# A change to a kernel

A Trainium2 kernel in raw Bass. Each change is traced through the code before it is run; then its result is given, and at the end why.

## The inputs

From the reference program:

~~~python
D_MODEL = 1024
BATCH = 1
SEQ = 256
DEPTH = 2
N_MIXERS = 2
SB_HEADS = 16
SB_HEAD_DIM = D_MODEL // SB_HEADS
SB_BLOCK = 128
RET_HEADS = 4
RET_QK_DIM = D_MODEL // RET_HEADS
RET_V_DIM = 2 * D_MODEL // RET_HEADS
RET_CHUNK = 128
ROPE_BASE = 10000.0
MLP_HIDDEN = 4 * D_MODEL
RMS_EPS = 1e-6
GN_EPS = 1e-6
N_SB_LAYERS = (DEPTH + N_MIXERS - 1) // N_MIXERS
N_RET_LAYERS = DEPTH // N_MIXERS
F32 = jnp.float32
N_A_LAYERS = DEPTH // 2
N_B_LAYERS = DEPTH - N_A_LAYERS
EPS = 1e-6
NEG_INF = -1e30
ROPE_THETA = 10000.0
GLA_HEADS = 4
GLA_DK = D_MODEL // (2 * GLA_HEADS)
GLA_DV = D_MODEL // GLA_HEADS
GLA_GATE_RANK = 16
GLA_TAU = 16.0
GLA_CHUNK = 64
GLA_IN = 2 * GLA_HEADS * GLA_DK + 2 * GLA_HEADS * GLA_DV + GLA_GATE_RANK
NSA_HEADS = 16
NSA_KV_HEADS = 4
NSA_GROUP = NSA_HEADS // NSA_KV_HEADS
NSA_HEAD_DIM = D_MODEL // NSA_HEADS
CMP_BLOCK = 32
CMP_STRIDE = 16
CMP_HIDDEN = 4 * NSA_HEAD_DIM
SEL_BLOCK = 64
SEL_TOPK = 16
WINDOW = 512
NSA_QCHUNK = 32
FFN_DIM = 2816
def setup_inputs(seed=0):
    out = dict(first_inputs(seed))
    for name, value in second_inputs(seed + 1).items():
        if name != "x":
            out[name + "_2"] = value
    return out
def setup_inputs(seed=0):
    import zlib
    import numpy as np
    out = dict(_drawn_inputs(seed))
    spreads = {}
    factors = {'norm_ffn_2': 3.129,
     'gla_norm_2': 4.837,
     'kv_norm_2': 8.0,
     'cmp_pe_k_2': 64.0,
     'cmp_pe_v_2': 64.0,
     'ffn_conv_b_2': 3.095,
     'norm_final_2': 8.678}
    for name, (base, spread) in spreads.items():
        noise = np.random.default_rng([zlib.crc32(name.encode()), seed]).standard_normal(out[name].shape)
        drawn = base * np.exp(spread * noise) if base else spread * noise
        out[name] = __import__('jax').numpy.asarray(drawn.astype(out[name].dtype))
    for name, factor in factors.items():
        out[name] = (out[name] * factor).astype(out[name].dtype)
    return out
~~~

## The kernel

This version passes the check below. Parts that the changes do not touch are left out, as marked.

~~~python
import numpy as np
import concourse.bass as bass
from concourse import mybir
F32 = mybir.dt.float32
F32R = mybir.dt.float32r
I32 = mybir.dt.int32
ALU = mybir.AluOpType
ACT = mybir.ActivationFunctionType
AX = mybir.AxisListType
T = 256
D = 1024
P = 128
TT = T // P
KT = D // P
PIECE = 2048
RING = 3
EPS = 1e-6
NEG = -1e30
SB_HEADS, RET_HEADS, GLA_HEADS, NSA_HEADS, NSA_KV = 16, 4, 4, 16, 4
# ... lines 20 to 22 left out
CMP = 16
# ... lines 24 to 27 left out
S_BALPHA = S_CONV + 2 * FFN_TILES * 8
S_W2K = S_BALPHA + 4
S_W2V = S_W2K + 2 * P
S_PE = S_W2V + 2 * 64
S_ALPHA = S_PE + 2 * 16
S_ID = S_ALPHA + 512
S_TOTAL = S_ID + P
N_LOW = KT * 16
N_GATE = KT * 48
N_TOTAL = N_LOW + N_GATE + 80
TAB = 1100
# ... lines 39 to 41 left out
C_RCOS, C_RSIN, C_SWAP, C_CAUSAL = 0, T, 2 * T, 2 * T + P
C_CADD = C_CAUSAL + 384
C_CMUL = C_CADD + TT * CMP
C_BD = C_CMUL + TT * CMP
# ... lines 46 to 51 left out
G_NSA = 161
G_END = 212
ARENA = 17408
def build(nc, ws, small, narrow, tables, decay, rows, x_in, out):
    from contextlib import ExitStack
    ctx = ExitStack()
    with ctx:
        def sb(name, shape, dt=F32):
            return ctx.enter_context(nc.sbuf_tensor(name, shape, dt))
        def sem(name):
            return ctx.enter_context(nc.semaphore(name))
# ... lines 63 to 65 left out
        x_hi, x_lo = sb("x_hi", [P, KT, T], F32R), sb("x_lo", [P, KT, T], F32R)
        y_hi, y_lo = sb("y_hi", [P, 12, T], F32R), sb("y_lo", [P, 12, T], F32R)
        n_hi, n_lo = sb("n_hi", [P, N_TOTAL], F32R), sb("n_lo", [P, N_TOTAL], F32R)
        sm = sb("sm", [P, S_TOTAL])
        tab = sb("tab", [P, TAB])
# ... lines 71 to 73 left out
        arena = sb("arena", [P, ARENA])
        ps = ctx.enter_context(nc.psum_tensor("ps", [P, 8, 512], F32))
        ident = sm[:, S_ID:S_ID + P]
# ... lines 77 to 80 left out
        def region(at, *dims):
            n = int(np.prod(dims))
            assert at + n <= ARENA, (at, n)
            v = arena[:, at:at + n]
            if len(dims) == 2:
                v = v.rearrange("p (a b) -> p a b", b=dims[1])
            if len(dims) == 3:
                v = v.rearrange("p (a b c) -> p a b c", b=dims[1], c=dims[2])
            return v
# ... lines 90 to 103 left out
        gl_v, gl_r = region(2048, TT, D), region(4096, TT, D)
        gl_c, gl_x, gl_l = region(6144, 4, T), region(7168, 4, T), region(8192, 4, T)
        gl_w = [region(9216 + 1024 * j, 4, T) for j in range(8)]
        gl_a = [region(8192, 4, P), region(8192 + 512, 4, P)]
        def gl_level(v, j):
            return v.rearrange("p a t -> p (a t)").rearrange("p (b n) -> p b n", n=2 << j)
        gl_across = gl_x[:, 0:2, :].rearrange("p a (b c) -> p (a b) c", c=P)
        gl_low = gl_l[0:16, 0, :]
        ns_raw = region(2048, 2, NSA_KV, T)
# ... lines 113 to 120 stand in the diff
        ns_l = region(7208, 2, 2, 2)
        ns_f = region(7216, 2, 2, 2)
        ns_cm, ns_cl = region(7232, TT, 16), region(7264, TT, 16)
        ns_vbd = region(7296, 2, 8, 64)
        ns_kd = region(8320, 2, NSA_KV, T)
        ns_v = region(10368, TT, 512)
        ns_q, ns_qr = region(11392, KT, T), region(13440, KT, T)
        ns_k, ns_t1 = region(15488, 2, 2, T), region(4608, 2, 2, T)
        ns_p = region(15488, 2, 2, 384)
        ns_cs, ns_cp = region(2048, TT, 16, CMP), region(2560, 4, P)
        ns_pre, ns_gt = region(7296, 2, T), region(7808, T)
        ns_xh = y_hi[:, 0:8, :].rearrange("p a t -> p (a t)")[:, 0:1920].rearrange("p (i l n) -> p i l n", i=2, n=60)
        ns_xl = y_lo[:, 0:8, :].rearrange("p a t -> p (a t)")[:, 0:1920].rearrange("p (i l n) -> p i l n", i=2, n=60)
        ns_xhf, ns_xlf = (y[:, 0:8, :].rearrange("p a t -> p (a t)") for y in (y_hi, y_lo))
        loaded = sem("small_loaded")
        x_loaded = [sem(f"x_loaded{t}") for t in range(TT)]
        half_done = sem("first_token_tile_done")
        tab_in, row_in = sem("tables_loaded"), sem("row_loaded")
        weights_in = [sem(f"weights_in{s}") for s in range(RING)]
        hi_ready, lo_ready = sem("piece_hi"), sem("piece_lo")
        done = sem("piece_done")
        n_ready = sem("narrow_split")
        ss_ready, ms_ready, rstd_ready = sem("sumsq_ready"), sem("meansq_ready"), sem("rstd_ready")
        xs_ready, xt_done = sem("xs_ready"), sem("norm_transposed")
        xT_hi, xT_lo = sem("xT_hi"), sem("xT_lo")
        h_ready = sem("h_ready")
        pow_ready = sem("power_ready")
        act_step, dve_step = sem("act_step"), sem("dve_step")
        stored = sem("stored")
        class Evac:
            def __init__(self, name):
                self.freed = sem(name + "_unit_freed")
        def bank(u):
            return 4 + u % 3
# ... lines 155 to 185 left out
        sb_u, rt_u, gl_u, ns_u = Evac("sb"), Evac("ret"), Evac("gla"), Evac("nsa")
        sbz, sbc, sbe, sbl, sbm = sem("sb_z"), sem("sb_clipped"), sem("sb_exp"), sem("sb_log"), sem("sb_softplus")
        sbs, sbt, sbx, sba, sbo, sbv = (sem("sb_masked"), sem("sb_summed"), sem("sb_weights"), sem("sb_wmasked"),
                                        sem("sb_out"), sem("sb_out_copied"))
        mlp_s = [(sem(f"mlp{i}_freed"), sem(f"mlp{i}_hidden"), sem(f"mlp{i}_hi"), sem(f"mlp{i}_square")) for i in range(2)]
        y_h = sem("sb_out_hi")
        ffn_s = [(sem(f"ffn{i}_freed"), sem(f"ffn{i}_hidden"), sem(f"ffn{i}_base"), sem(f"ffn{i}_tap"),
                  sem(f"ffn{i}_silu"), sem(f"ffn{i}_product"), sem(f"ffn{i}_hi")) for i in range(2)]
        rt_qk, rt_sc, rt_dec, rt_o, rt_of, rt_ms, rt_rs, rt_yr, rt_tr, rt_ya, rt_yd = (
            sem("ret_qk"), sem("ret_scores"), sem("ret_decayed"), sem("ret_o"), sem("ret_o_free"),
            sem("ret_var"), sem("ret_rstd"), sem("ret_y"), sem("ret_transposed"), sem("ret_yT_hi"), sem("ret_yT_lo"))
        gl_pj, gl_x_r, gl_e, gl_lg, gl_df, gl_ex, gl_wr, gl_lv, gl_cp, gl_o, gl_s, gl_m, gl_p, gl_yr, gl_tr, gl_ya, gl_yd, gl_rg = (
            sem("gla_small_proj"), sem("gla_logit"), sem("gla_exp"), sem("gla_log"), sem("gla_diff"), sem("gla_decay"),
            sem("gla_w"), sem("gla_level"), sem("gla_level_copied"), sem("gla_o"), sem("gla_sumsq"), sem("gla_meansq"),
# ... lines 200 to 206 stand in the diff
            sem("nsa_tanh"), sem("nsa_gelu"), sem("nsa_cmp_kv"), sem("nsa_kc"), sem("nsa_vbd"), sem("nsa_roped"))
        ns_kdr, ns_cq, ns_ci, ns_ce, ns_cpr, ns_ct, ns_cc = (
            sem("nsa_kd"), sem("nsa_cmp_scores"), sem("nsa_cmp_shifted"), sem("nsa_cmp_exp"), sem("nsa_cmp_p"),
            sem("nsa_cmp_pT"), sem("nsa_cmp_pT_copied"))
        ns_qk, ns_add, ns_mx, ns_ex, ns_co, ns_pr, ns_tp, ns_tc, ns_o, ns_oa, ns_od = (
            sem("nsa_scores"), sem("nsa_masked"), sem("nsa_max"), sem("nsa_exp"), sem("nsa_coef"), sem("nsa_p"),
            sem("nsa_pT"), sem("nsa_pT_copied"), sem("nsa_o"),
            sem("nsa_oT_hi"), sem("nsa_oT_lo"))
        block = ctx.enter_context(nc.Block())
        @block.sync
        def _(sp):
            for t in range(TT):
                sp.dma_start(h[:, t, :], x_in[t * P:(t + 1) * P, :]).then_inc(x_loaded[t], 16)
            def stream(g, turn=None):
                if turn is not None or g >= RING:
                    sp.wait_ge(lo_ready, plus(g - RING + 1, turn, RING))
                src = ws[g] if turn is None else ws[bass.ds(turn * RING + g, 1), :, :].rearrange("a p n -> p (a n)")
                sp.dma_start(ring[:, g % RING, :], src).then_inc(weights_in[g % RING], 16)
# ... lines 225 to 237 left out
        def _(pool):
# ... lines 239 to 263 left out
            for u in range(8):
                dst = rt_q if u < 4 else rt_k
# ... lines 266 to 269 left out
                gp.tensor_tensor(v[:, 1, :], b[:, 0:T], a[:, T:2 * T], ALU.add).then_inc(rt_qk, 1)
# ... lines 271 to 281 left out
            for j in range(8):
# ... lines 283 to 285 left out
                gp.tensor_tensor(w, w, k, ALU.mult).then_inc(gl_wk, 1)
            pool.wait_ge(row_in, 32)
            for t in range(TT):
                pool.wait_ge(gl_sl, t + 1)
                gp.tensor_tensor(gl_r[:, t, :], gl_r[:, t, :], rowg[:, :], ALU.mult).then_inc(gl_rg, 1)
# ... lines 291 to 295 left out
            def ffn(n):
                freed, ready, base, tap, sl, pr, hh = ffn_s[n]
                st = ffn_h[n]
                def up(c, turn):
                    for u in (2 * c, 2 * c + 1):
                        pool.wait_ge(sl, plus(u + 1, turn, 6))
                        gp.tensor_tensor(prod[:, u % 2, :], silu[:, u % 2, :], conv[:, u % 2, 1, :], ALU.mult)\
                          .then_inc(pr, 1)
                        pool.wait_ge(hh, plus(u + 1, turn, 6))
                        i = 4 * (c % 3) + u % 2
                        gp.tensor_tensor(y_lo[:, i, :], prod[:, u % 2, :], y_hi[:, i, :].bitcast(F32), ALU.subtract)\
                          .then_inc(ready, 1)
                st.run(pool, up, lambda c, turn: None)
            ffn(0)
            norm_power(7)
            pool.wait_ge(tab_in, 80)
# ... lines 312 to 318 stand in the diff
            for it in range(16):
                pool.wait_ge(ns_co, it + 1)
                for t in range(2):
                    v = ns_s[:, it % 3, :, P * t:P * t + P * (t + 1)]
                    f = ns_f[:, it % 2, :, t:t + 1].broadcast_to([P, 2, P * (t + 1)])
                    r = gp.tensor_tensor(v, v, f, ALU.mult)
# ... lines 325 to 329 left out
        def _(pe):
            mm = nc.tensor.matmul
# ... lines 332 to 340 left out
            def x_tiles(n, k):
                if k % 2 == 0:
                    pe.wait_ge(xT_lo, 4 * XT_OF[n] + k // 2 + 1)
            def split(g, turn=None, each=0):
                pe.wait_ge(lo_ready, plus(g + 1, turn, each))
            def mm3(o, lh, ll, rh, rl, start, stop):
                mm(o, lh, rh, start=start, stop=False, skip_group_check=True)
                mm(o, lh, rl, start=False, stop=False, skip_group_check=True)
                return mm(o, ll, rh, start=False, stop=stop, skip_group_check=True)
            def transposed(g, u, freed, first=None, turn=None, each=0, units=0):
                split(g, turn, each)
                if u >= 3:
                    pe.wait_ge(freed, plus(u - 2, turn, units))
                s = g % RING
                for j in range(2):
                    for k in range(KT):
                        if first is not None and j == 0:
                            x_tiles(first, k)
                        c = k * 256 + j * P
                        r = mm3(ps[:, bank(u), j * T:(j + 1) * T], w_hi[:, s, c:c + P], w_lo[:, s, c:c + P],
                                x_hi[:, k, :], x_lo[:, k, :], k == 0, k == KT - 1)
                r.then_inc(done, 1)
            def natural(g, u, freed):
                for e in range(2):
# ... lines 365 to 374 left out
                    r.then_inc(done, 1)
            def accumulate(g, tiles, first, last, turn=None, each=0):
# ... lines 377 to 385 left out
                r.then_inc(done, 1)
# ... lines 387 to 551 left out
            norm(6)
            hidden(6, ffn_h[0], ffn_s[0][0], ffn_s[0][1])
            norm(7)
            for u in range(4):
                transposed(G_NSA + u, u, ns_u.freed, first=7 if u == 0 else None)
# ... lines 557 to 633 stand in the diff
            def ns_qk_(it):
                br, pr = it // 8, it % 8
                if it == 0:
                    pe.wait_ge(ns_kdr, 2)
                    pe.wait_ge(ns_qrr, 4)
# ... lines 639 to 654 left out
            def ns_pv_(it):
                br, pr = it // 8, it % 8
                pe.wait_ge(ns_tc, it + 1)
                for i in range(2):
                    v = ns_v[:, :, br * 256 + (pr // 2) * 64:br * 256 + (pr // 2) * 64 + 64]
                    p_ = ns_p[:, it % 2, i, :]
                    o = ps[64 * i:64 * i + 64, pr // 2, (pr % 2) * T:(pr % 2 + 1) * T]
                    first = br == 0 and pr % 2 == 0
                    mm(o, v[:, 0, :], p_[:, 0:T], start=first, stop=False, skip_group_check=True)
                    r = mm(o[:, P:T], v[:, 1, :], p_[:, T:384], start=False, stop=br == 1, skip_group_check=True)
                return r
            ns_qk_(0)
            ns_qk_(1)
            for it in range(16):
                if it + 2 < 16:
# ... lines 670 to 679 stand in the diff
            for i in range(4):
                accumulate(G_NSA + 14 + i, (2 * i, 2 * i + 1), i == 0, i == 3)
            norm(8)
            hidden(8, ffn_h[1], ffn_s[1][0], ffn_s[1][1])
        @block.scalar
        def _(act):
            A = nc.scalar.activation
            steps = [0]
            act.dma_start(sm[:, :], small).then_inc(loaded, 16)
            act.dma_start(narrow_raw, narrow).then_inc(loaded, 16)
            act.dma_start(tab[:, :], tables[0]).then_inc(tab_in, 16)
            act.dma_start(rowg[:, :], rows[0:1, :].partition_broadcast(P)).then_inc(row_in, 16)
            def link(ins):
                steps[0] += 1
                ins.then_inc(act_step, 1)
                act.wait_ge(act_step, steps[0])
            def sumsq(n):
                for t in range(TT):
# ... lines 698 to 701 left out
                    A(xs[:, t, :], h[:, t, :], ACT.Square, accum_out=ssq[:, t:t + 1]).then_inc(ss_ready, 1)
            def hi(g, turn=None, each=0):
                s = g % RING
                act.wait_ge(weights_in[s], 16 * (g // RING + 1) + (0 if turn is None else turn * (16 * each // RING)))
                A(w_hi[:, s, :], ring[:, s, :], ACT.Copy).then_inc(hi_ready, 1)
            def refill(g, turn=None, each=0):
                if g + RING < G_END:
                    act.wait_ge(done, plus(g + 1, turn, each))
                    hi(g + RING, turn, each)
            def norm_tiles(n):
                i = XT_OF[n]
                for b in range(4):
                    act.wait_ge(xt_done, 4 * i + b + 1)
                    for k in (2 * b, 2 * b + 1):
                        c = S_GAIN + GAIN_OF[n] * KT + k
                        r = A(x_hi[:, k, :], ps[:, 4 + b, (k % 2) * T:(k % 2 + 1) * T], ACT.Copy, scale=sm[:, c:c + 1])
                    r.then_inc(xT_hi, 1)
# ... lines 719 to 722 left out
            def evac(u, g, dst, freed, func=ACT.Copy, scale=1.0, after=None):
                if after is not None:
                    act.wait_ge(freed, after)
                act.wait_ge(done, g + 1)
                A(dst, ps[:, bank(u), :], func, scale=scale).then_inc(freed, 1)
            def mlp(n):
                freed, ready, hh, sq = mlp_s[n]
                st = mlp_h[n]
                def up(c, turn):
                    for u in (2 * c, 2 * c + 1):
                        g = st.up(c) + u % 2
                        act.wait_ge(done, plus(g + 1, turn, st.each))
                        if u >= 2:
                            act.wait_ge(ready, plus(u - 1, turn, 6))
                        A(relu[:, u % 2, :], ps[:, bank(u), :], ACT.Relu).then_inc(freed, 1)
# ... lines 738 to 746 left out
            def ffn(n):
                freed, ready, base, tap, sl, pr, hh = ffn_s[n]
# ... lines 749 to 753 left out
                def up(c, turn):
                    for u in (2 * c, 2 * c + 1):
                        g = st.up(c) + u % 2
                        act.wait_ge(done, plus(g + 1, turn, st.each))
                        if u >= 2:
                            act.wait_ge(ready, plus(u - 1, turn, 6))
                        for e in range(2):
                            r = A(conv[:, u % 2, e, :], ps[:, bank(u), e * T:(e + 1) * T], ACT.Identity,
                                  scale=par(u, 4 + e, turn), bias=par(u, 6 + e, turn))
# ... lines 763 to 765 left out
                        A(silu[:, u % 2, :], conv[:, u % 2, 0, :], ACT.Silu).then_inc(sl, 1)
                        act.wait_ge(pr, plus(u + 1, turn, 6))
# ... lines 768 to 779 left out
            for u in range(8):
                if u == 4:
                    act.wait_ge(n_ready, 2)
                evac(u, G_SB + u, (sb_q if u < 4 else sb_k)[:, 2 * (u % 4):2 * (u % 4) + 2, :], sb_u.freed,
                     scale=0.125 if u < 4 else 1.0)
# ... lines 785 to 827 left out
            for i in range(8):
                act.wait_ge(rt_rs, i // 2 + 1)
                v = rt_g[:, i % 2, (i // 2) * 512:(i // 2 + 1) * 512]
                A(v, v, ACT.Copy, scale=rs8[:, i:i + 1]).then_inc(rt_yr, 1)
            for g in range(10):
                if g < 8:
                    act.wait_ge(rt_tr, g + 1)
                    if g >= 6:
                        act.wait_ge(done, G_RET + 24 + g - 6 + 1)
# ... lines 837 to 843 left out
            act.dma_start(tab[:, :], tables[2]).then_inc(tab_in, 16)
# ... lines 845 to 851 left out
            for u in range(1, 5):
                dst = (gl_q if u < 3 else gl_k)[:, 2 * ((u - 1) % 2):2 * ((u - 1) % 2) + 2, :]
# ... lines 854 to 856 left out
            A(gl_l[:, :, :], gl_l[:, :, :], ACT.Exp).then_inc(gl_e, 1)
            act.wait_ge(gl_e, 1)
            A(gl_l[:, :, :], gl_l[:, :, :], ACT.Ln, bias=1.0).then_inc(gl_lg, 1)
            refill(G_GLA + 4)
            for j in range(8):
# ... lines 862 to 864 left out
                A(w, w, ACT.Exp, scale=-1.0 / 16.0).then_inc(gl_ex, 1)
# ... lines 866 to 872 left out
            for t in range(TT):
                act.wait_ge(gl_u.freed, 15)
                A(gl_r[:, t, :], gl_r[:, t, :], ACT.Silu).then_inc(gl_sl, 1)
# ... lines 876 to 882 left out
            for g in range(4):
                act.wait_ge(gl_tr, g + 1)
                A(y_hi[:, 2 * g:2 * g + 2, :], ps[:, g, :].rearrange("p (a t) -> p a t", t=T), ACT.Copy).then_inc(gl_ya, 1)
# ... lines 886 to 889 left out
            act.dma_start(tab[:, :], tables[3]).then_inc(tab_in, 16)
# ... lines 891 to 894 left out
            for u in range(2):
                act.wait_ge(done, G_NSA + u + 1)
                for o in range(2):
                    src = ps[64 * o:64 * o + 64, bank(u), :].rearrange("p (a t) -> p a t", t=T)
                    A(ns_raw[0:64, u, o:o + 3:2, :], src, ACT.Copy)
                    r = A(ns_raw[64:128, u, o:o + 3:2, 0:T - 1], src[:, :, 1:T], ACT.Copy)
                r.then_inc(ns_u.freed, 1)
                refill(G_NSA + u)
            for u in range(2, 4):
                evac(u, G_NSA + u, ns_k[:, u - 2, :, :], ns_u.freed)
                refill(G_NSA + u)
# ... lines 906 to 943 stand in the diff
                    for t in range(2):
                        v = ns_s[:, it % 3, i, P * t:P * t + P * (t + 1)]
                        r = A(v, v, ACT.Exp, bias=ns_m[:, it % 2, i, t:t + 1], accum_out=ns_l[:, it % 2, i, t:t + 1])
                r.then_inc(ns_ex, 1)
            def ns_copy(it):
                act.wait_ge(ns_tp, it + 1)
                A(ns_p[:, it % 2, :, :], ps[:, 6:8, 0:384], ACT.Copy).then_inc(ns_tc, 1)
            ns_exp(0)
# ... lines 952 to 965 stand in the diff
                A(y_hi[:, 2 * g:2 * g + 2, :], ps[:, g, :].rearrange("p (a t) -> p a t", t=T), ACT.Copy)\
                    .then_inc(ns_oa, 1)
            for i in range(3):
                refill(G_NSA + 14 + i)
            norm(8, G_NSA + 17)
# ... lines 971 to 973 left out
        def _(dve):
            V = nc.vector
            steps, residuals = [0], [0]
            def link(ins):
                steps[0] += 1
                ins.then_inc(dve_step, 1)
                dve.wait_ge(dve_step, steps[0])
            def mean_square(n, t):
                dve.wait_ge(ss_ready, 2 * n + t + 1)
                V.tensor_scalar(msq[:, t:t + 1], ssq[:, t:t + 1], 1.0 / D, EPS, ALU.mult, ALU.add).then_inc(ms_ready, 1)
# ... lines 984 to 987 left out
            def refill(g, turn=None, each=0):
                if g + RING < G_END:
                    lo(g + RING, turn, each)
            def norm_tiles(n):
                i = XT_OF[n]
                for b in range(4):
                    dve.wait_ge(xT_hi, 4 * i + b + 1)
                    for k in (2 * b, 2 * b + 1):
                        c = S_GAIN + GAIN_OF[n] * KT + k
                        r = V.scalar_tensor_tensor(x_lo[:, k, :], ps[:, 4 + b, (k % 2) * T:(k % 2 + 1) * T],
                                                   sm[:, c:c + 1], x_hi[:, k, :].bitcast(F32), ALU.mult, ALU.subtract)
                    r.then_inc(xT_lo, 1)
            def scaled(n):
                for t in range(TT):
# ... lines 1002 to 1004 left out
                    V.tensor_scalar(xs[:, t, :], h[:, t, :], rstd[:, t:t + 1], None, ALU.mult).then_inc(xs_ready, 1)
# ... lines 1006 to 1013 left out
            def natural_norm(n, row, dst, ready):
                dve.wait_ge(row_in, 16 * (row + 1))
                for t in range(TT):
# ... lines 1017 to 1019 left out
                    V.scalar_tensor_tensor(dst[:, t, :], h[:, t, :], rstd[:, t:t + 1], rowg[:, :],
                                           ALU.mult, ALU.mult).then_inc(ready, 1)
            def residual(n, g):
                for j in range(4):
# ... lines 1024 to 1026 left out
                    if j == 2:
                        mean_square(n, 0)
                        dve.wait_ge(done, g + 1)
                    v = h[:, j // 2, (j % 2) * 512:(j % 2 + 1) * 512]
                    V.tensor_tensor(v, ps[:, j, :], v, ALU.add).then_inc(h_ready, 1)
            def mlp(n):
                freed, ready, hh, sq = mlp_s[n]
                st = mlp_h[n]
                def up(c, turn):
                    for u in (2 * c, 2 * c + 1):
                        dve.wait_ge(freed, plus(u + 1, turn, 6))
                        v = relu[:, u % 2, :]
                        V.tensor_tensor(square[:, u % 2, :], v, v, ALU.mult).then_inc(sq, 1)
# ... lines 1040 to 1050 left out
            def ffn(n):
                freed, ready, base, tap, sl, pr, hh = ffn_s[n]
# ... lines 1053 to 1121 left out
            for u in range(8):
# ... lines 1123 to 1125 left out
                src = ps[:, bank(u), :].rearrange("p (a t) -> p a t", t=T)
# ... lines 1127 to 1136 left out
            for i in range(8):
# ... lines 1138 to 1141 left out
                V.scalar_tensor_tensor(v, ps[:, i % 4, :], mv[:, i, 0:1], v, ALU.subtract, ALU.mult).then_inc(rt_of, 1)
                if i % 2 == 1:
                    V.tensor_scalar(ms8[:, i - 1:i + 1], mv[:, i - 1:i + 1, 1], EPS, None, ALU.add).then_inc(rt_ms, 1)
# ... lines 1145 to 1187 left out
            for j in range(8):
# ... lines 1189 to 1191 left out
                V.tensor_tensor(w, w, q, ALU.mult).then_inc(gl_wr, 1)
                if j < 5:
                    refill(G_GLA + 7 + j)
            dve.wait_ge(tab_in, 64)
# ... lines 1196 to 1218 left out
                dve.wait_ge(gl_ya, g + 1)
                y_pair(2 * g, g, gl_yd)
            for i in range(2):
                refill(G_GLA + 12 + i)
            residual(6, G_GLA + 15)
            norm(6, G_GLA + 14, G_GLA + 15)
# ... lines 1225 to 1234 stand in the diff
                    o = ns_x[:, i, l, :].rearrange("p (a n) -> p a n", n=15)
# ... lines 1236 to 1315 stand in the diff
                dve.wait_ge(ns_ce, 1)
                link(V.tensor_reduce(cl, c3, AX.X, ALU.add))
                link(V.reciprocal(cl, cl))
                link(V.tensor_tensor(ns_cl[:, :, :], ns_cl[:, :, :], ns_gate[:, :, 0:16], ALU.mult))
                for t in range(TT):
                    r = V.tensor_tensor(ns_cs[:, t, :, :], ns_cs[:, t, :, :], cmask(C_CMUL, t), ALU.mult)
                link(r)
                V.tensor_tensor(c3, c3, cl.unsqueeze(2).broadcast_to([P, 32, CMP]), ALU.mult).then_inc(ns_cpr, 1)
# ... lines 1324 to 1336 left out
            def ns_coef(it):
                dve.wait_ge(ns_ex, it + 1)
                l, f = ns_l[:, it % 2, :, :], ns_f[:, it % 2, :, :]
                link(V.reciprocal(f, l))
                br, pr = it // 8, it % 8
                g = ns_gate[:, :, 16 * (br + 1) + 2 * pr:16 * (br + 1) + 2 * pr + 2].rearrange("p t h -> p h t")
                V.tensor_tensor(f, f, g, ALU.mult).then_inc(ns_co, 1)
            ns_scores(0)
            ns_coef(0)
            ns_scores(1)
# ... lines 1347 to 1358 stand in the diff
            for i in range(2):
                refill(G_NSA + 14 + i)
            residual(8, G_NSA + 17)
            norm(8, G_NSA + 16, G_NSA + 17)
            ffn(1)
            residual(9, G_FFN[1] + 32)
# ... lines 1365 to 1403 left out
def kernel(**inputs):
# ... lines 1405 to 1408 left out
    def cols(w, c):
        ws.append(w[:, c].reshape(KT, P, 256).transpose(1, 0, 2).reshape(P, PIECE))
# ... lines 1411 to 1442 left out
    mixer(a["w_ret_in"][0], 8, 8, a["w_ret_out"][0])
    mlp(1)
    mixer(a["gla_w_in_2"][0], 4, 4, a["gla_w_o_2"][0])
    ffn(0)
    kv, win = a["nsa_w_kv_2"], a["nsa_w_in_2"][0]
# ... lines 1448 to 1458 stand in the diff
    ws = np.stack(ws)
    assert len(ws) == G_END
    small = np.zeros((P, S_TOTAL), np.float32)
    for g, v in enumerate((a["g_mix"][0], a["g_mlp"][0], a["g_mix"][1], a["g_mlp"][1], a["norm_mix_2"][0],
                           a["norm_ffn_2"][0], a["kv_norm_2"], a["norm_mix_2"][1], a["norm_ffn_2"][1])):
        small[:, S_GAIN + g * KT:S_GAIN + (g + 1) * KT] = v.reshape(KT, P).T
# ... lines 1465 to 1490 left out
~~~

## The check

Each version is built for the chip and then run in the instruction-level simulator with its race detector on. The run must end, and the outputs must be finite and agree with the reference within bounds. A version can fail by a data race, a semaphore race, a deadlock, NaN or inf, wrong values, a read of memory that it has not written, or a refusal by the build. The simulator fills memory that was never written with NaN and refuses most reads of bytes that still belong to an earlier tile.

## Change 1, to the kernel above

~~~diff
--- before.py
+++ after.py
@@ -113,8 +113,8 @@
         ns_x = region(4096, 2, 16, 60)
         ns_t2 = region(4096, 2, T)
         ns_s = region(4096, 3 * 2, 384).rearrange("p (s i) n -> p s i n", i=2)
-        ns_h = region(6016, 4, 2, 64)
-        ns_hv = region(6528, 2, 2, P)
+        ns_h = region(0, 4, 2, 64)
+        ns_hv = region(512, 2, 2, P)
         ns_kc = region(3072, NSA_KV, 2 * CMP)
         ns_gate = region(7104, TT, 48)
         ns_m = region(7200, 2, 2, 2)
@@ -200,7 +200,7 @@
             sem("gla_rstd"), sem("gla_y"), sem("gla_transposed"), sem("gla_yT_hi"), sem("gla_yT_lo"), sem("gla_gate"))
         gl_mx, gl_az, gl_wk = sem("gla_softplus"), sem("gla_tree_zero"), sem("gla_w_keys")
         gl_sl, ns_xf, ns_xhr = sem("gla_silu"), sem("nsa_blocks_f32"), sem("nsa_blocks_hi")
-        ns_cos = sem("nsa_cos_product")
+        ns_cos, ns_cqa = sem("nsa_cos_product"), sem("nsa_cmp_scores_copied")
         ns_prr, ns_gtr = sem("nsa_inner_hidden"), sem("nsa_gates_transposed")
         ns_pj, ns_xr, ns_hd, ns_sq, ns_u1, ns_th, ns_hr, ns_kv, ns_kcr, ns_vr, ns_qrr = (
             sem("nsa_small_proj"), sem("nsa_blocks"), sem("nsa_hidden"), sem("nsa_square"), sem("nsa_inner"),
@@ -312,7 +312,7 @@
             pool.wait_ge(ns_xr, 2)
             rcos = tab[:, C_RCOS:C_RCOS + T].unsqueeze(1).broadcast_to([P, 2, T])
             for i in range(6):
-                pool.wait_ge(ns_u.freed, 4 if i < 2 else 8 + i)
+                pool.wait_ge(ns_u.freed, 4 if i < 2 else 6 + i)
                 dst, raw = (ns_t1[:, i, :, :], ns_k[:, i, :, :]) if i < 2 else \
                     (ns_qr[:, 2 * (i - 2):2 * (i - 2) + 2, :], ns_q[:, 2 * (i - 2):2 * (i - 2) + 2, :])
                 gp.tensor_tensor(dst, raw, rcos, ALU.mult).then_inc(ns_cos, 1)
@@ -557,77 +557,81 @@
             natural(G_NSA + 4, 4, ns_u.freed)
             pe.wait_ge(ns_u.freed, 6)
             norm("7b")
+            for k in range(KT):
+                x_tiles("7b", k)
+                c = N_LOW + 48 * k
+                r = mm3(ps[:, bank(6), 0:T], n_hi[:, c:c + P], n_lo[:, c:c + P], x_hi[:, k, :], x_lo[:, k, :],
+                        k == 0, k == KT - 1)
+            r.then_inc(ns_pj, 1)
+            for u in range(7, 11):
+                transposed(G_NSA - 1 + u, u, ns_u.freed)
+                if u == 7:
+                    pe.wait_ge(ns_gtr, 1)
+                    for t in range(TT):
+                        r = nc.tensor.transpose(ps[:, bank(6), T + t * 64:T + t * 64 + 48],
+                                                ns_gt[0:48, t * P:(t + 1) * P], ident[0:48, 0:48])
+                    r.then_inc(ns_pj, 1)
+            pe.wait_ge(tab_in, 80)
+            swap = tab[:, C_SWAP:C_SWAP + P]
+            def ns_swap(i):
+                pe.wait_ge(ns_u.freed, 9 + i)
+                src = ns_k[:, i, :, :] if i < 2 else ns_q[:, 2 * (i - 2):2 * (i - 2) + 2, :]
+                mm(ps[:, bank(11 + i), :], swap, src, start=True, stop=True).then_inc(ns_pj, 1)
+            for i in range(3):
+                if i == 2:
+                    pe.wait_ge(ns_u.freed, 11)
+                ns_swap(i)
             pe.wait_ge(ns_xr, 2)
             for i in range(2):
                 for e in range(2):
-                    g = G_NSA + 6 + 2 * i + e
+                    g = G_NSA + 10 + 2 * i + e
                     split(g)
                     s = g % RING
                     for l in range(8):
                         w, x = l * 256, (16 * i + 8 * e + l) * 60
-                        r = mm3(ps[:, i, 0:256], ns_xhf[:, x:x + P], ns_xlf[:, x:x + P],
+                        r = mm3(ps[:, 2 + i, 0:256], ns_xhf[:, x:x + P], ns_xlf[:, x:x + P],
                                 w_hi[:, s, w:w + 256], w_lo[:, s, w:w + 256], e + l == 0, e * l == 7)
                     r.then_inc(done, 1)
-            pe.wait_ge(tab_in, 80)
-            swap = tab[:, C_SWAP:C_SWAP + P]
-            def ns_swap(u, src):
-                pe.wait_ge(ns_u.freed, u - 2)
-                mm(ps[:, bank(u), :], swap, src, start=True, stop=True).then_inc(ns_pj, 1)
-            for i in range(2):
-                ns_swap(6 + i, ns_k[:, i, :, :])
-            pe.wait_ge(ns_u.freed, 6)
-            for k in range(KT):
-                x_tiles("7b", k)
-                c = N_LOW + 48 * k
-                r = mm3(ps[:, bank(8), 0:T], n_hi[:, c:c + P], n_lo[:, c:c + P], x_hi[:, k, :], x_lo[:, k, :],
-                        k == 0, k == KT - 1)
-            r.then_inc(ns_pj, 1)
-            for u in range(9, 13):
-                transposed(G_NSA + 1 + u, u, ns_u.freed)
-                if u == 9:
-                    pe.wait_ge(ns_gtr, 1)
-                    for t in range(TT):
-                        r = nc.tensor.transpose(ps[:, bank(8), T + t * 64:T + t * 64 + 48],
-                                                ns_gt[0:48, t * P:(t + 1) * P], ident[0:48, 0:48])
-                    r.then_inc(ns_pj, 1)
-                    for i in range(2):
-                        pe.wait_ge(ns_prr, i + 1)
-                        for c in range(2):
-                            r = nc.tensor.transpose(ps[:, i, 256 + c * 64:256 + c * 64 + 60],
-                                                    ns_pre[0:60, i, c * P:(c + 1) * P], ident[0:60, 0:60])
-                        r.then_inc(ns_hd, 1)
-            pe.wait_ge(ns_hr, 2)
-            for c in range(2):
-                r = mm(ps[:, 2, 0:64], sm[:, S_W2K + c * P:S_W2K + (c + 1) * P], ns_h[:, 2, c, :],
-                       start=c == 0, stop=c == 1)
-            r.then_inc(ns_kv, 1)
-            for i in range(2):
-                ns_swap(13 + i, ns_q[:, 2 * i:2 * i + 2, :])
-            pe.wait_ge(ns_hr, 3)
-            for g in range(2):
+                    if 2 * i + e < 3:
+                        ns_swap(3 + 2 * i + e)
+            def ns_hidden_t():
+                for i in range(2):
+                    pe.wait_ge(ns_prr, i + 1)
+                    for c in range(2):
+                        r = nc.tensor.transpose(ps[:, 2 + i, 256 + c * 64:256 + c * 64 + 60],
+                                                ns_pre[0:60, i, c * P:(c + 1) * P], ident[0:60, 0:60])
+                    r.then_inc(ns_hd, 1)
+            def ns_cmp_kv():
+                pe.wait_ge(ns_hr, 3)
                 for c in range(2):
-                    r = mm(ps[:, 3, g * 64:(g + 1) * 64], ns_hv[:, g, c, :],
-                           sm[:, S_W2V + c * 64:S_W2V + (c + 1) * 64], start=c == 0, stop=c == 1)
-            r.then_inc(ns_kv, 1)
-            for i in range(2, 4):
-                ns_swap(13 + i, ns_q[:, 2 * i:2 * i + 2, :])
-            pe.wait_ge(ns_kcr, 1)
-            for t in range(TT):
-                for pr in range(NSA_HEADS // 2):
-                    c = t * T + pr * 2 * CMP
-                    r = mm(ps[:, 7, c:c + 2 * CMP], ns_q[:, pr, t * P:(t + 1) * P], ns_kc[:, pr // 2, :],
-                           start=True, stop=True)
-            r.then_inc(ns_cq, 1)
+                    r = mm(ps[:, 2, 384:448], sm[:, S_W2K + c * P:S_W2K + (c + 1) * P], ns_h[:, 2, c, :],
+                           start=c == 0, stop=c == 1)
+                r.then_inc(ns_kv, 1)
+                for g in range(2):
+                    for c in range(2):
+                        r = mm(ps[:, 3, 384 + g * 64:384 + (g + 1) * 64], ns_hv[:, g, c, :],
+                               sm[:, S_W2V + c * 64:S_W2V + (c + 1) * 64], start=c == 0, stop=c == 1)
+                r.then_inc(ns_kv, 1)
+            def ns_cmp_qk():
+                pe.wait_ge(ns_kcr, 1)
+                pe.wait_ge(ns_vr, 2)
+                pe.wait_ge(ns_tc, 4)
+                for t in range(TT):
+                    for pr in range(NSA_HEADS // 2):
+                        c = t * T + pr * 2 * CMP
+                        r = mm(ps[:, 7, c:c + 2 * CMP], ns_q[:, pr, t * P:(t + 1) * P], ns_kc[:, pr // 2, :],
+                               start=True, stop=True)
+                r.then_inc(ns_cq, 1)
+                pe.wait_ge(ns_cqa, 1)
             def ns_cmp_t():
                 pe.wait_ge(ns_cpr, 1)
-                pe.wait_ge(ns_tc, 8)
+                pe.wait_ge(ns_tc, 11)
                 for i in range(4):
                     r = nc.tensor.transpose(ps[:, 7, i * P:(i + 1) * P],
                                             ns_cs[:, i % 2, 8 * (i // 2):8 * (i // 2) + 8, :], ident)
                 r.then_inc(ns_ct, 1)
                 pe.wait_ge(ns_cc, 1)
             def ns_cmp_v():
-                pe.wait_ge(ns_vr, 2)
                 for pr in range(NSA_HEADS // 2):
                     mm(ps[:, pr // 2, (pr % 2) * T:(pr % 2 + 1) * T], ns_vbd[:, pr // 4, 2 * (pr % 4):2 * (pr % 4) + 2, :],
                        ns_cp[:, 2 * (pr // 4):2 * (pr // 4) + 2, :], start=False, stop=False, skip_group_check=True)
@@ -670,10 +674,16 @@
                     ns_qk_(it + 2)
                 if it:
                     ns_pv_(it - 1)
-                if it == 8:
+                if it == 4:
+                    ns_cmp_qk()
+                if it == 11:
                     ns_cmp_t()
                 ns_t_(it)
-                if it == 8:
+                if it == 0:
+                    ns_hidden_t()
+                if it == 2:
+                    ns_cmp_kv()
+                if it == 11:
                     ns_cmp_v()
             ns_pv_(15).then_inc(ns_o, 1)
             pe.wait_ge(ns_od, 4)
@@ -906,38 +916,41 @@
             refill(G_NSA + 4)
             for t in range(TT):
                 evac(4 + t, G_NSA + 5, ns_v[:, t, :], ns_u.freed)
-            for i in range(2):
-                act.wait_ge(ns_xf, i + 1)
-                A(ns_xh[:, i, :, :], ns_x[:, i, :, :], ACT.Copy).then_inc(ns_xhr, 1)
             refill(G_NSA + 5)
             norm_tiles("7b")
+            act.wait_ge(ns_pj, 1)
+            A(ns_gt[0:48, :], ps[0:48, bank(6), 0:T], ACT.Sigmoid).then_inc(ns_gtr, 1)
+            act.wait_ge(ns_pj, 2)
+            A(ns_gate[:, :, :], ps[:, bank(6), T:T + 128].rearrange("p (t n) -> p t n", n=64)[:, :, 0:48],
+              ACT.Copy).then_inc(ns_u.freed, 1)
+            for u in range(7, 11):
+                evac(u, G_NSA - 1 + u, ns_q[:, 2 * (u - 7):2 * (u - 7) + 2, :], ns_u.freed, scale=0.125)
+                refill(G_NSA - 1 + u)
+                if u == 7:
+                    for i in range(2):
+                        act.wait_ge(ns_xf, i + 1)
+                        A(ns_xh[:, i, :, :], ns_x[:, i, :, :], ACT.Copy).then_inc(ns_xhr, 1)
             for i in range(2):
-                refill(G_NSA + 6 + 2 * i)
-                act.wait_ge(done, G_NSA + 8 + 2 * i)
-                A(ns_pre[0:60, i, :], ps[0:60, i, 0:256], ACT.Copy).then_inc(ns_prr, 1)
-                refill(G_NSA + 7 + 2 * i)
-            act.wait_ge(ns_pj, 3)
-            A(ns_gt[0:48, :], ps[0:48, bank(8), 0:T], ACT.Sigmoid).then_inc(ns_gtr, 1)
-            act.wait_ge(ns_u.freed, 8)
-            act.wait_ge(ns_pj, 4)
-            A(ns_gate[:, :, :], ps[:, bank(8), T:T + 128].rearrange("p (t n) -> p t n", n=64)[:, :, 0:48],
-              ACT.Copy).then_inc(ns_u.freed, 1)
-            for u in range(9, 13):
-                evac(u, G_NSA + 1 + u, ns_q[:, 2 * (u - 9):2 * (u - 9) + 2, :], ns_u.freed, scale=0.125)
-                refill(G_NSA + 1 + u)
-                if u == 9:
-                    for i in range(2):
-                        act.wait_ge(ns_hd, i + 1)
-                        x = ps[:, i, 256:384].rearrange("p (c n) -> p c n", n=64)[:, :, 0:60]
-                        A(ns_h[:, i, :, 0:60], x, ACT.Square).then_inc(ns_sq, 1)
-                    for i in range(2):
-                        act.wait_ge(ns_u1, i + 1)
-                        A(ns_h[:, i, :, 0:60], ns_h[:, i, :, 0:60], ACT.Tanh, scale=0.7978845608028654).then_inc(ns_th, 1)
-            act.wait_ge(ns_kv, 1)
-            for o in range(2):
-                r = A(ns_kc[64 * o:64 * o + 64, :, CMP * o:CMP * o + CMP],
-                      ps[64 * o:64 * o + 64, 2, 0:64].rearrange("p (a n) -> p a n", n=CMP), ACT.Copy, scale=0.5)
-            r.then_inc(ns_kcr, 1)
+                refill(G_NSA + 10 + 2 * i)
+                act.wait_ge(done, G_NSA + 12 + 2 * i)
+                A(ns_pre[0:60, i, :], ps[0:60, 2 + i, 0:256], ACT.Copy).then_inc(ns_prr, 1)
+                if i == 0:
+                    refill(G_NSA + 11)
+            def ns_gelu_square():
+                for i in range(2):
+                    act.wait_ge(ns_hd, i + 1)
+                    x = ps[:, 2 + i, 256:384].rearrange("p (c n) -> p c n", n=64)[:, :, 0:60]
+                    A(ns_h[:, i, :, 0:60], x, ACT.Square).then_inc(ns_sq, 1)
+            def ns_gelu_tanh():
+                for i in range(2):
+                    act.wait_ge(ns_u1, i + 1)
+                    A(ns_h[:, i, :, 0:60], ns_h[:, i, :, 0:60], ACT.Tanh, scale=0.7978845608028654).then_inc(ns_th, 1)
+            def ns_cmp_keys():
+                act.wait_ge(ns_kv, 2)
+                for o in range(2):
+                    r = A(ns_kc[64 * o:64 * o + 64, :, CMP * o:CMP * o + CMP],
+                          ps[64 * o:64 * o + 64, 2, 384:448].rearrange("p (a n) -> p a n", n=CMP), ACT.Copy, scale=0.5)
+                r.then_inc(ns_kcr, 1)
             def ns_exp(it):
                 act.wait_ge(ns_mx, it + 1)
                 for i in range(2):
@@ -952,14 +965,22 @@
             for it in range(16):
                 if it:
                     ns_copy(it - 1)
-                if it == 8:
+                if it == 3:
+                    ns_cmp_keys()
+                if it == 11:
                     act.wait_ge(ns_ct, 1)
                     A(ns_cp[:, :, :], ps[:, 7, :], ACT.Copy).then_inc(ns_cc, 1)
                 if it + 1 < 16:
                     ns_exp(it + 1)
+                if it == 1:
+                    ns_gelu_square()
                 if it == 2:
+                    ns_gelu_tanh()
+                if it == 6:
                     act.wait_ge(ns_ci, 1)
                     A(ns_cs[:, :, :, :], ns_cs[:, :, :, :], ACT.Exp).then_inc(ns_ce, 1)
+                if it == 8:
+                    refill(G_NSA + 13)
             ns_copy(15)
             act.wait_ge(ns_o, 1)
             for g in range(4):
@@ -1225,10 +1246,12 @@
             ffn(0)
             residual(7, G_FFN[0] + 32)
             norm(7, G_FFN[0] + 32)
+            dve.wait_ge(tab_in, 80)
+            for g in range(6):
+                refill(G_NSA + g)
+            norm_tiles("7b")
             link(V.memset(ns_h[:, 2:4, :, :], 0.0))
-            dve.wait_ge(tab_in, 80)
-            for g in range(4):
-                refill(G_NSA + g)
+            V.memset(ns_kc[:, :, :], 0.0)
             for i in range(2):
                 dve.wait_ge(ns_u.freed, i + 1)
                 for l in range(16):
@@ -1236,80 +1259,81 @@
                     pe_ = sm[:, S_PE + 16 * i + l:S_PE + 16 * i + l + 1]
                     r = V.tensor_scalar(o, ns_raw[:, i, :, 2 * l:2 * l + 16 * 14 + 1:16], pe_, None, ALU.add)
                 r.then_inc(ns_xf, 1)
-            refill(G_NSA + 4)
+            refill(G_NSA + 6)
             for i in range(2):
                 dve.wait_ge(ns_xhr, i + 1)
                 V.tensor_tensor(ns_xl[:, i, :, :], ns_x[:, i, :, :], ns_xh[:, i, :, :].bitcast(F32), ALU.subtract)\
                  .then_inc(ns_xr, 1)
-            refill(G_NSA + 5)
-            norm_tiles("7b")
-            link(V.memset(ns_kc[:, :, :], 0.0))
-            for g in range(6, 10):
+            for g in range(7, 10):
                 refill(G_NSA + g)
+            dve.wait_ge(ns_xr, 2)
             rsin = tab[:, C_RSIN:C_RSIN + T].unsqueeze(1).broadcast_to([P, 2, T])
+            def ns_sin(i):
+                dve.wait_ge(ns_pj, 3 + i)
+                dve.wait_ge(ns_u.freed, 11 + i)
+                V.tensor_tensor(ns_t2[:, :, :], ps[:, bank(11 + i), :].rearrange("p (a t) -> p a t", t=T), rsin,
+                                ALU.mult).then_inc(ns_u.freed, 1)
+                dve.wait_ge(ns_u.freed, 12 + i)
+                dve.wait_ge(ns_cos, i + 1)
             for i in range(2):
-                dve.wait_ge(ns_pj, i + 1)
-                dve.wait_ge(ns_u.freed, 6 + i)
-                V.tensor_tensor(ns_t2[:, :, :], ps[:, bank(6 + i), :].rearrange("p (a t) -> p a t", t=T), rsin,
-                                ALU.mult).then_inc(ns_u.freed, 1)
-                dve.wait_ge(ns_u.freed, 7 + i)
-                dve.wait_ge(ns_cos, i + 1)
+                ns_sin(i)
                 for o in range(2):
                     for d in range(2):
                         r = V.tensor_tensor(ns_kd[64 * d:64 * d + 64, i, o:o + 3:2, :],
                                             ns_t1[64 * o:64 * o + 64, i, :, :], ns_t2[64 * o:64 * o + 64, :, :], ALU.add)
                 r.then_inc(ns_kdr, 1)
                 dve.wait_ge(ns_kdr, i + 1)
-            refill(G_NSA + 10)
-            for i in range(2):
-                x = ps[:, i, 256:384].rearrange("p (c n) -> p c n", n=64)[:, :, 0:60]
-                a = ns_h[:, i, :, 0:60]
-                dve.wait_ge(ns_sq, i + 1)
-                link(V.tensor_scalar(a, a, 0.044715, 1.0, ALU.mult, ALU.add))
-                V.tensor_tensor(a, x, a, ALU.mult).then_inc(ns_u1, 1)
-            for i in range(2):
-                dve.wait_ge(ns_th, i + 1)
-                o = ns_h[:, 2 + i, :, :].rearrange("p c (a n) -> p c a n", n=CMP)
-                for c in range(2):
-                    r = V.scalar_tensor_tensor(o[:, c, :, 0:15], ns_h[:, i, c, 0:60].rearrange("p (a n) -> p a n", n=15),
-                                               1.0, ps[:, i, 256 + c * 64:256 + c * 64 + 60].rearrange("p (a n) -> p a n", n=15),
-                                               ALU.add, ALU.mult)
-                r.then_inc(ns_hr, 1)
-            dve.wait_ge(ns_hr, 2)
-            for g in range(2):
-                for c in range(2):
-                    src = ns_h[:, 3, c, :].rearrange("p (a n) -> p a n", n=CMP)[:, 2 * g:2 * g + 2, :]
-                    dst = ns_hv[:, g, c, :].rearrange("p (a b n) -> p a b n", b=4, n=CMP)
-                    r = V.tensor_copy(dst, src.unsqueeze(2).broadcast_to([P, 2, 4, CMP]))
-            r.then_inc(ns_hr, 1)
-            for g in range(11, 14):
-                refill(G_NSA + g)
             for i in range(4):
-                dve.wait_ge(ns_pj, 5 + i)
-                dve.wait_ge(ns_u.freed, 13 + i)
-                V.tensor_tensor(ns_t2[:, :, :], ps[:, bank(13 + i), :].rearrange("p (a t) -> p a t", t=T), rsin,
-                                ALU.mult).then_inc(ns_u.freed, 1)
-                dve.wait_ge(ns_u.freed, 14 + i)
-                dve.wait_ge(ns_cos, 3 + i)
+                ns_sin(2 + i)
                 v = ns_qr[:, 2 * i:2 * i + 2, :]
                 V.tensor_tensor(v, v, ns_t2[:, :, :], ALU.add).then_inc(ns_qrr, 1)
                 dve.wait_ge(ns_qrr, i + 1)
-            dve.wait_ge(ns_kv, 2)
-            for g in range(2):
-                V.tensor_tensor(ns_vbd[:, g, :, :],
-                                ps[:, 3, g * 64:(g + 1) * 64].unsqueeze(1).broadcast_to([P, 8, 64]),
-                                tab[:, C_BD:C_BD + 8].unsqueeze(2).broadcast_to([P, 8, 64]), ALU.mult).then_inc(ns_vr, 1)
+                if i == 0:
+                    refill(G_NSA + 10)
+            def ns_gelu_inner():
+                for i in range(2):
+                    x = ps[:, 2 + i, 256:384].rearrange("p (c n) -> p c n", n=64)[:, :, 0:60]
+                    a = ns_h[:, i, :, 0:60]
+                    dve.wait_ge(ns_sq, i + 1)
+                    link(V.tensor_scalar(a, a, 0.044715, 1.0, ALU.mult, ALU.add))
+                    V.tensor_tensor(a, x, a, ALU.mult).then_inc(ns_u1, 1)
+            def ns_gelu():
+                for i in range(2):
+                    dve.wait_ge(ns_th, i + 1)
+                    o = ns_h[:, 2 + i, :, :].rearrange("p c (a n) -> p c a n", n=CMP)
+                    for c in range(2):
+                        x = ps[:, 2 + i, 256 + c * 64:256 + c * 64 + 60].rearrange("p (a n) -> p a n", n=15)
+                        r = V.scalar_tensor_tensor(o[:, c, :, 0:15],
+                                                   ns_h[:, i, c, 0:60].rearrange("p (a n) -> p a n", n=15),
+                                                   1.0, x, ALU.add, ALU.mult)
+                    r.then_inc(ns_hr, 1)
+                dve.wait_ge(ns_hr, 2)
+                for g in range(2):
+                    for c in range(2):
+                        src = ns_h[:, 3, c, :].rearrange("p (a n) -> p a n", n=CMP)[:, 2 * g:2 * g + 2, :]
+                        dst = ns_hv[:, g, c, :].rearrange("p (a b n) -> p a b n", b=4, n=CMP)
+                        r = V.tensor_copy(dst, src.unsqueeze(2).broadcast_to([P, 2, 4, CMP]))
+                r.then_inc(ns_hr, 1)
+            def ns_cmp_values():
+                dve.wait_ge(ns_kv, 2)
+                for g in range(2):
+                    V.tensor_tensor(ns_vbd[:, g, :, :],
+                                    ps[:, 3, 384 + g * 64:384 + (g + 1) * 64].unsqueeze(1).broadcast_to([P, 8, 64]),
+                                    tab[:, C_BD:C_BD + 8].unsqueeze(2).broadcast_to([P, 8, 64]), ALU.mult).then_inc(ns_vr, 1)
             c3 = ns_cs[:, :, :, :].rearrange("p t h n -> p (t h) n")
             cm = ns_cm[:, :, :].rearrange("p t h -> p (t h)")
             cl = ns_cl[:, :, :].rearrange("p t h -> p (t h)")
             def cmask(c, t):
                 return tab[:, c + t * CMP:c + (t + 1) * CMP].unsqueeze(1).broadcast_to([P, 16, CMP])
-            dve.wait_ge(ns_cq, 1)
-            for t in range(TT):
-                r = V.tensor_tensor(ns_cs[:, t, :, :], ps[:, 7, t * T:(t + 1) * T].rearrange("p (h n) -> p h n", n=CMP),
-                                    cmask(C_CADD, t), ALU.add)
-            link(r)
+            def ns_cmp_scores():
+                dve.wait_ge(ns_cq, 1)
+                for t in range(TT):
+                    r = V.tensor_tensor(ns_cs[:, t, :, :],
+                                        ps[:, 7, t * T:(t + 1) * T].rearrange("p (h n) -> p h n", n=CMP),
+                                        cmask(C_CADD, t), ALU.add)
+                r.then_inc(ns_cqa, 1)
             def ns_cmp_shift():
+                dve.wait_ge(ns_cqa, 1)
                 link(V.tensor_reduce(cm, c3, AX.X, ALU.max))
                 V.tensor_tensor(c3, c3, cm.unsqueeze(2).broadcast_to([P, 32, CMP]), ALU.subtract).then_inc(ns_ci, 1)
             def ns_cmp_p():
@@ -1347,12 +1371,22 @@
             for it in range(16):
                 if it + 2 < 16:
                     ns_scores(it + 2)
+                if it == 1:
+                    ns_gelu_inner()
+                if it == 4:
+                    ns_cmp_scores()
                 if it + 1 < 16:
                     ns_coef(it + 1)
-                if it == 1:
+                if it == 2:
+                    ns_gelu()
+                if it == 3:
+                    ns_cmp_values()
+                if it == 5:
                     ns_cmp_shift()
-                if it == 4:
+                if it == 7:
                     ns_cmp_p()
+                if it in (6, 8, 9):
+                    refill(G_NSA + {6: 11, 8: 12, 9: 13}[it])
             for g in range(4):
                 dve.wait_ge(ns_oa, g + 1)
                 y_pair(2 * g, g, ns_od)
@@ -1448,11 +1482,11 @@
     for j in (0, 1, 2, 4):
         cols(kv, slice(256 * j, 256 * (j + 1)))
     both(np.concatenate([kv[:, 256 * 3:256 * 4], kv[:, 256 * 5:256 * 6]], 1), 0)
+    for j in range(4):
+        cols(win, slice(256 * j, 256 * (j + 1)))
     for w in (a["cmp_k_w1_2"], a["cmp_v_w1_2"]):
         for r in (0, 1024):
             ws.append(w[r:r + 1024].reshape(8, P, 256).transpose(1, 0, 2).reshape(P, PIECE))
-    for j in range(4):
-        cols(win, slice(256 * j, 256 * (j + 1)))
     for r in range(0, D, 256):
         rows_(a["nsa_w_o_2"][0], r)
     ffn(1)
~~~

### Trace

1. The hunks in order.
   - Regions: `ns_h` moves 6016→0 (512 columns) and `ns_hv` 6528→512 (512 columns), so they span arena 0..1024.
   - Semaphore `ns_cqa` is added.
   - Pool: the cosine wait becomes `6 + i` for i ≥ 2.
   - PE: gates go first (bank(6)), then q units 7..10, swaps as units 11..16, and the compressor MLP into banks 2 and 3. Hidden transposes, k/v and compressed scores move into the attention loop at it 0, 2, 4, and `ns_cmp_t`/`ns_cmp_v` at 11.
   - ACT: same reorder, with three helpers. `ns_gelu_square` runs at it 1, `ns_gelu_tanh` at 2, `ns_cmp_keys` at 3, the exp at 6, the `ns_cp` copy at 11.
   - DVE: refills move up, `ns_sin`, helpers at loop points 1..9.
   - Host: `win` columns precede the compressor weights.

2. Weight order. Old indices: kv 0..3, both 4 and 5, compressor 6..9, win 10..13, out 14..17. New: win 6..9, compressor 10..13. PE `transposed(G_NSA - 1 + u, ...)` with u=7..10 gives 6..9, and the compressor uses `G_NSA + 10 + 2 * i + e` = 10..13. ACT evac g = 6..9 agrees, and `done` at `G_NSA + 12 + 2*i` covers pieces 11 and 13. Consistent.

3. `ns_u.freed` count. Units 0..3 give 4, the two `ns_v` evacs give 6. The gate copy gives 7, q evacs 8..11, `ns_sin(0..5)` 12..17. Only ACT increments up to 11 and only DVE after it. ACT issues in order, yet can the gate copy be passed by DVE? `ns_sin(0)` waits 11, and `ns_sin(i)` waits 11+i, so no mixing. Pool for i=2..5 waits 8..11, exactly q unit i-2. Good.

4. PSUM bank reuse, bank(u)=4+u%3. Unit 6→4, 7→5, 8→6, 9→4, 10→5, 11→6, 12→4, 13→5, 14→6, 15→4, 16→5. Gates in bank 4 follow `norm("7b")`, which uses banks 4..7; PE waits freed 6 and `x_tiles` waits for `xT_lo`, so after k=6 all four banks are read. At k=0 only b=0 (bank 4) is read, and bank 4 is the destination. Closed. Unit 7 (bank 5): wait freed ≥5 met, and the last `x_tiles` wait closes the read. Gate transposes into bank 4 columns 256..: they follow `ns_gtr` 1, after the ACT read. Unit 9 waits freed 7, the gate copy. Unit 10 waits 8, swap 0 (bank 6) waits 9, swap 1 waits 10, swap 2 (bank 5) waits 11, swap 3 (bank 6) waits 12. Each matches the evacuation of the unit three before.

5. `ns_pj` count: gates 1, gate transposes 2, swaps 3..8. `ns_sin(i)` waits 3+i. Good. PE issues swaps 0..2 before `ns_xr`, and 3..5 after pieces 10, 11, 12.

6. Does this deadlock with the weight ring? `refill(g)` fetches g+3. DVE runs refills G_NSA+0..5 first, making lo for 3..8, before `norm_tiles("7b")`. `lo(8)` needs ACT's `hi(8)`, issued in ACT `refill(G_NSA+5)` before ACT `norm_tiles("7b")`; PE has done 5 by then without DVE. But the old code kept `ns_xf` production between; ACT no longer waits `ns_xf` until after unit 7's evac. ACT evac of units 0..3 does not wait DVE except through pieces. Closed. DVE then forms `ns_xf`, then `refill(6)` = lo(9), which needs ACT hi(9) in `refill(G_NSA+6)`, after unit 7's evac and before its `ns_xf` wait. Then DVE waits `ns_xhr`, ACT gives it, DVE refills 7, 8, 9 (lo 10..12). `hi(12)` needs done of piece 9, unit 10, needing freed 8. Fine. DVE `ns_sin(0)` needs swap 0, issued after unit 10. Fine. `refill(10)` (lo 13) comes after i=0 of the q loop, `ns_sin(2)`: PE's third swap precedes piece 10. ACT `refill(G_NSA+10)` waits done 10, which needs `lo(10)`, done by DVE. Then piece 11, swap 4, piece 12, swap 5, piece 13 needs lo 13. `ns_sin(3)` needs swap 3 after piece 10. No cycle.

7. Later refills. ACT: `refill(10)`, done 11 and 12, `refill(11)` at i=0, then `refill(12)` at i=1, `refill(13)` at it 8. DVE refills 11, 12, 13 at it 6, 8, 9; ACT's hi(16) at it 8 comes after `ns_exp(9)`. DVE at it 9 has issued `ns_scores(11)` and `ns_coef(10)`, needing `ns_exp(10)`, ACT it 9, after hi(16). ACT at it 8 does not wait on DVE's it-9 refill. Ring slots for hi need `done` of 11, 12, 13, all passed. Good.

8. `ns_t2` aliases `ns_x` at 4096, and `ns_t1` aliases `ns_x` at 4608..5632. Pool writes `ns_t1` after `ns_xr` 2. DVE waits `ns_xr` 2 itself. `ns_s` spans 4096..6400; `ns_scores(0)` follows on DVE after `ns_qrr` 4 and `ns_kdr`, so `ns_t2` is read. Is `ns_h` at 0 hit by another live buffer? `ns_cs` is 2048..2560 and `ns_cp` 2560..3072, `ns_kc` 3072..3584, `ns_raw` 2048..4096: arena 0..2048 has no other printed ns view.

9. What else used arena 0..1024? The FFN buffers and lines 90..103 are left out; FFN work of layer 6 ends before DVE's `residual(7)` and `norm(7)`, and the memset of `ns_h[:, 2:4]` follows those on DVE. PE reads complete by then. `ns_xhf` reads x..x+P columns, 1860+128=1988 of 2048, as before.

10. But `V.memset(ns_kc[:, :, :], 0.0)` now stands before the `ns_xf` loop. `ns_raw = region(2048, 2, NSA_KV, T)` covers 2·4·256 = 2048 columns, 2048..4096. `ns_kc = region(3072, ...)` covers 3072..3200. So the memset lies inside `ns_raw[:, 1, 0, 0:128]`, the first head of u=1. ACT writes that with `A(ns_raw[0:64, u, o:o + 3:2, :], src, ACT.Copy)`, o=0, head 0. Is the DVE memset after ACT's write or before?

11. Order before the memset: DVE ran `refill(G_NSA+0..5)` and `norm_tiles("7b")`. The latter waits `xT_hi` of "7b", which ACT increments after its `ns_raw` writes in program order, and after PE waited `ns_u.freed` 6. So the memset certainly follows the `ns_raw` writes by ACT.

12. Then the loop `ns_raw[:, i, :, 2 * l:2 * l + 16 * 14 + 1:16]` for i=1 reads head 0 tokens 0..255, of which 0..127 are now zero. Could i=1's column count be different? u strides NSA_KV·T = 1024, so u=1 starts at exactly 3072. `ns_kc` is `NSA_KV * 2 * CMP` = 4·32 = 128 columns. The overlap is exact.

13. In the old code the memset came after `ns_xr`, past every `ns_raw` read. Now blocks of value head 0 starting in tokens 0..127 become only positional bias, so the compressed values of KV head 0 are wrong. No NaN: zero is finite. Is the memset ordered against the following read? The memset carries no `link`; the read on the same engine is a read-after-write. The waits on `ns_u.freed` i+1 are long met and do not order it. The Trainium skill's VectorE page says DRAIN does not make a same-engine read-after-write safe and a semaphore is needed. Between memset and the i=1 reads stand sixteen i=0 instructions and no wait on the memset's own completion. The link before it covers only `ns_h`.

14. Would a race detector see the pair? The passing code has an analogous unlinked pair only with waits in between: `link(V.memset(ns_kc))` was linked. Here the unlinked memset is followed by `tensor_scalar` reads with nothing but already-satisfied waits; `r.then_inc(ns_xf, 1)` signals and is not waited on by DVE before i=1. Hence a write and a read of 3072..3200 by one engine are unordered by semaphore. The skill page measured one intervening DVE op as removing the staleness, and sixteen intervene, so in effect the zero is read; whether a detector credits this is not settled by the page.

15. Remaining: `ns_kc` write by ACT at it 3 comes after `ns_kv` 2. Scores in bank 7 wait `ns_tc` 4, held until DVE's `ns_cqa` copy. `ns_cmp_v` in banks 0..3 at it 11: hidden data in banks 2, 3 are read by `ns_vr` before `ns_cmp_qk` at it 4, while `ns_pv_(0)` at it 1 writes `ps[.., pr // 2, ..]` = bank 0; pr 4 (bank 2) occurs at it 5, after `ns_cmp_qk` has waited `ns_vr` 2 and `ns_kcr`. Closed.

16. Forecast: the memset destroys half of value head 0's raw rows on every schedule, certain wrong values. The same pair, unlinked, is also a race if the detector demands a semaphore on the same engine; the original's habit of `link` around dependent pairs suggests it does. Wrong values appear only on comparison at the end of the run, while a detector would stop earlier. The size matters too: a quarter of the heads' compressed values over half the blocks enters the output gated, which likely exceeds bounds.

Verdict before the run: it gives wrong values (chance of passing: 4 in 100).

### Result

The version failed with a data race.

~~~text
RaceCondition: Single-core race (core 0)
READ(arena) without proper synchronization with prior op WRITE(arena) which is DVE instruction #583, but this READ is only synchronized with DVE instructions through #582.
Prior Instruction I-10591 : DVE Memset wait:S[dve_step]>=18 out=[dt.float32@arena_set+3072:[[17408, 128], [1, 128]]] mode=Const constant=0 
Current Instruction I-10610 : DVE TensorScalarPtr wait:S[nsa_unit_freed]>=2 out=[dt.float32@arena_set+5056:[[17408, 128], [1, 60]]] in=[dt.float32@arena_set+3072:[[17408, 128], [256, 4], [16, 15]], dt.float32@sm_set+828:[[1484, 128], [1, 1]]] op0=AluOpType.add reverse0=False op1=AluOpType.bypass reverse1=False apply_transpose=False is_tensor_scalar_addr=False is_scalar_tensor_tensor=False is_tensor_tensor_scan=False negate_second_output=False 
~~~

## Trying a fix

Steps 10 to 13 found it: I-10591, DVE #583, is the `ns_kc` memset at arena 3072; I-10610 reads `ns_raw` there, ordered only through #582, its `nsa_unit_freed` wait notwithstanding. A link alone keeps the zeros, so the memset must follow `ns_xr` 2, linked again.

~~~diff
--- before.py
+++ after.py
@@ -1252,5 +1252,4 @@
             norm_tiles("7b")
             link(V.memset(ns_h[:, 2:4, :, :], 0.0))
-            V.memset(ns_kc[:, :, :], 0.0)
             for i in range(2):
                 dve.wait_ge(ns_u.freed, i + 1)
@@ -1268,4 +1267,5 @@
                 refill(G_NSA + g)
             dve.wait_ge(ns_xr, 2)
+            link(V.memset(ns_kc[:, :, :], 0.0))
             rsin = tab[:, C_RSIN:C_RSIN + T].unsqueeze(1).broadcast_to([P, 2, T])
             def ns_sin(i):
~~~

DVE's wait for `ns_xr` 2 puts the memset behind every `ns_raw` read, and `link` completes it before DVE's later increments of `ns_hr`, on which `ns_kv`, the ACT copy into `ns_kc` and `ns_kcr` depend. No count changes except `dve_step`, which `link` counts itself. The remaining risk is a second fault in the reordered loop, or a left-out buffer in arena 0 to 1024; the printed waits show neither. Chance of passing: 86 in 100.

The patched version passed the check.

The run confirms that the moved memset clears the race and leaves the values within bounds; the patched version was not run on a chip. This cures the fault and gives up only the memset's early place. "must follow `ns_xr` 2, linked again" is too strong: any ordered place after the `ns_raw` reads and before ACT's copy would serve, and no DVE instruction reads `ns_kc`.

## Why change 1 failed

The Trainium skill's VectorE page says that program order on one engine does not make a read-after-write safe. Before the change, the waits for `ns_xhr`, which follow every `ns_raw` read, stood ahead of the linked memset.

A chip would be harmed: ACT's `ns_raw` data is overwritten, and that page measured one intervening DVE instruction as removing staleness, so zeros would be read (not run).

The trace in hindsight. Steps 10 to 14 found the overlap, the lost `link` and the unordered pair. Step 16 then ranked it wrongly: it chose wrong values while saying that "a detector would stop earlier". Step 14 left open whether sixteen intervening instructions count as an order. That measurement concerns what the silicon reads; it supplies no semaphore, and the check is for unsynchronised access. DVE code showed the need: it waits on `dve_step`, `ns_kdr` or `ns_qrr` between its own dependent instructions.

Step 13 also overstates the damage. Zeroed columns are tokens 0..127 on partitions 0..63 and tokens 1..128 on partitions 64..127, because the latter hold data shifted by one. Blocks starting at 0 to 96 are wiped; the block starting at 112 is wiped only partly. Step 8 gives `ns_kc` as 3072..3584; it has 128 columns, as steps 10 and 12 count. Step 6 says that PE reaches piece 5 "without DVE", but `split` in `transposed` makes piece 3 wait for `lo_ready`, which DVE's `refill(G_NSA)` supplies; the order still closes because DVE issues that refill earlier. Step 14 calls the passing code's pair "unlinked", though the line it quotes is linked.

The two regions still overlap in the patched version; the loss of live data and the race, which the trace treated as two faults, are both absent from it.

To carry over. When a write moves ahead of reads of an aliased region, compute the column overlap and look for a wait that covers the write's completion before the first same-engine read that overlaps it. The wait may be on the write itself or on a later compute instruction of that engine, as `link(r)` after a loop is. If there is none, and no explicit drain between the two either, forecast the race ahead of any wrong values, however many instructions intervene. If there is one, the race is gone, but live data that the write replaces is still lost.
